# A change to a kernel

A Trainium2 kernel in raw Bass. Each change is traced through the code before it is run; then its result is given, and at the end why.

## The inputs

From the reference program:

~~~python
D_MODEL = 1024
BATCH = 1
SEQ = 512
DEPTH = 1
N_META = 16
HEAD_DIM = 64
SWA_Q_HEADS = D_MODEL // (2 * HEAD_DIM)
SWA_KV_HEADS = max(SWA_Q_HEADS // 4, 1)
SWA_GROUP = SWA_Q_HEADS // SWA_KV_HEADS
FOX_HEADS = D_MODEL // (2 * HEAD_DIM)
SWA_Q_W = SWA_Q_HEADS * HEAD_DIM
SWA_KV_W = SWA_KV_HEADS * HEAD_DIM
FOX_W = FOX_HEADS * HEAD_DIM
D_MIX = SWA_Q_W + FOX_W
OFF_QA = SWA_Q_W
OFF_KA = OFF_QA + SWA_KV_W
OFF_VA = OFF_KA + SWA_KV_W
OFF_QB = OFF_VA + FOX_W
OFF_KB = OFF_QB + FOX_W
OFF_VB = OFF_KB + FOX_W
D_PROJ = OFF_VB + FOX_HEADS
WINDOW = 128
BLOCK = 128
N_BUCKETS = 32
MAX_DISTANCE = 128
D_FF = -(-8 * D_MODEL // (3 * 256)) * 256
EPS = 1e-6
NEG_INF = -1e30
DEPTH_2 = 2
CONF_WIDTH = 512
CONF_KERNEL = 31
SC_WIDTH = 512
SC_KERNEL = 3
MLA_HEADS = 8
QK_NOPE = 64
QK_ROPE = 32
V_HEAD = 64
Q_LORA = 384
KV_LORA = 256
MLA_WIDTH = MLA_HEADS * V_HEAD
ROPE_THETA = 10000.0
Q_BLOCK = 128
N_BRANCH = 3
LN_EPS = 1e-5
RMS_EPS = 1e-6
ADA_SCALE = 0.5
def setup_inputs(seed=0):
    out = dict(first_inputs(seed))
    for name, value in second_inputs(seed + 1).items():
        if name != "x":
            out[name + "_2"] = value
    return out
def setup_inputs(seed=0):
    import zlib
    import numpy as np
    out = dict(_drawn_inputs(seed))
    spreads = {}
    factors = {'sinks': 8.0,
     'b_ada_2': 4.742,
     'conv_a_w_2': 3.335,
     'conv_a_b_2': 8.0,
     'ln_a_g_2': 8.0,
     'ln_a_b_2': 8.0,
     'w_a_out_2': 3.112,
     'q_norm_g_2': 8.0,
     'kv_norm_g_2': 8.0,
     'w_uq_2': 8.0,
     'w_ukv_2': 5.327,
     'w_c_out_2': 5.282}
    for name, (base, spread) in spreads.items():
        noise = np.random.default_rng([zlib.crc32(name.encode()), seed]).standard_normal(out[name].shape)
        drawn = base * np.exp(spread * noise) if base else spread * noise
        out[name] = __import__('jax').numpy.asarray(drawn.astype(out[name].dtype))
    for name, factor in factors.items():
        out[name] = (out[name] * factor).astype(out[name].dtype)
    return out
~~~

## The kernel

This version passes the check below. Parts that the changes do not touch are left out, as marked.

~~~python
import math
from contextlib import ExitStack
import numpy as np
import concourse.bass as bass
from concourse import mybir
ALU = mybir.AluOpType
ACT = mybir.ActivationFunctionType
AX = mybir.AxisListType
F32 = mybir.dt.float32
F32R = mybir.dt.float32r
I32 = mybir.dt.int32
P = 128
T = 512
NM = 16
D = 1024
KD = D // P
DH = 64
HEADS = 8
FF = 2816
KF = FF // P
NB = T // P
LAYERS = 2
# ... lines 23 to 26 left out
MLA_SCALE = (64 + 32) ** -0.5
# ... lines 28 to 31 left out
SLOT = 2048
NBUF = 3
# ... lines 34 to 38 left out
N_SLOTS = SLOTS1 + LAYERS * SLOTS2
ROW_W, ROW_M = 384, 272
ROW = ROW_W + ROW_M
V_BADA, V_CAW = 0, 24
V_CAB = V_CAW + KC * TAPS
V_LAG, V_LAB = V_CAB + KC, V_CAB + 2 * KC
# ... lines 45 to 54 left out
    def add(self, k=1):
        self.n += k
# ... lines 57 to 64 left out
class Chain:
    def __init__(self, eng, sem, base=0):
        self.eng, self.sem, self.base, self.n = eng, sem, base, 0
# ... lines 68 to 73 left out
    def link(self, ins):
        self.need(self.mark(ins))
TF1, TF2 = 3 + NB + 1 + 3 + 6 + 6 + KF + 2 * KD - 1, 68
FILL1 = (5 + 3 + 4 + 4 + KF + 1, 4 + 3 + 4 + 4 + KF + 1)
# ... lines 78 to 90 stand in the diff
Q2_TILES, QA_TILES, OF_TILES = 2, 4, 8
DENSE_STEPS = KD * (Q2_TILES + QA_TILES) + 4 * OF_TILES
# ... lines 93 to 102 left out
def tiles_ended(j):
    return [dense_step(i)[0] for i in range(dense_until(j - 1), dense_until(j))
            if dense_step(i)[1] == dense_step(i)[2] - 1]
# ... lines 106 to 127 left out
def program(nc, a, out):
    ctx = ExitStack()
    with ctx:
        base = (nc.sbuf_base + 31) // 32 * 32
        at = [base]
        def sb_at(name, shape, dt, offset):
            assert offset + 4 * int(np.prod(shape[1:])) <= nc.sbuf_usable_end // 32 * 32, name
            return nc.alloc_sbuf_tensor_at(name, shape, dt, offset=offset)
        def sb(name, shape, dt=F32, offset=None):
            if offset is not None:
                at[0] = offset
            t = sb_at(name, shape, dt, at[0])
            at[0] += (4 * int(np.prod(shape[1:])) + 31) // 32 * 32
            return t
        def sem(name):
            return ctx.enter_context(nc.semaphore(name))
        h = sb("h", [P, KD, T])
        o_xh = at[0]
        Xh1 = sb("Xh1", [P, KD, NM + T], F32R)
        Xh = sb_at("Xh", [P, KD, T], F32R, o_xh)
        o_xl = at[0]
        Xl1 = sb("Xl1", [P, KD, NM + T], F32R)
        Xf1 = sb_at("Xf1", [P, KD, NM + T], F32, o_xl)
# ... lines 151 to 153 left out
        w_raw = sb("w_raw", [P, NBUF, SLOT])
# ... lines 155 to 157 left out
        ident = sb("ident", [P, P])
        ones = sb("ones", [P, P])
        mask = sb("mask", [P, NM + 384 + P])
        vec1 = sb("vec1", [P, 4 * KD])
        vec2 = sb("vec2", [P, LAYERS, NV2])
        ropec = sb("ropec", [P, 4])
        ada = sb("ada", [P, LAYERS * 24])
        eps = sb("eps", [P, 2])
        pos = sb_at("pos", [P, T], I32, at[0])
        rope_q = sb("rope_q", [P, T])
# ... lines 168 to 174 stand in the diff
        rinv = sb("rinv", [P, 4])
        esink = sb("esink", [P, 4])
# ... lines 177 to 181 left out
        bfb = sb("bfb", [P, 8])
# ... lines 183 to 185 left out
        ntab = sb("ntab", [33, 8])
# ... lines 187 to 191 left out
        Qb = sb("Qb", [P, HEADS, T])
        Qa = sb("Qa", [P, 4, T])
        o_kb = at[0]
        Kb = sb("Kb", [P, HEADS, NM + T])
        o_ka = at[0]
        at[0] += 4 * (NM + T)
        V = sb("V", [P, NB, 640])
        Vm = sb("Vm", [P, 640])
        y1 = sb_at("y1", [P, KD, T], F32, o_qb)
# ... lines 201 to 216 left out
        tabb_hi = sb("tabb_hi", [33, HEADS, P], F32R, offset=o_p)
        o_hot = at[0]
        onehot = sb("onehot", [33, ROW])
        onehot_r = sb_at("onehot_r", [33, ROW], F32R, o_hot)
        tabb_lo = sb("tabb_lo", [33, HEADS, P], F32R)
        assert at[0] <= o_end
        cum_tri = sb("cum_tri", [P, NM + T], offset=o_end)
# ... lines 224 to 230 stand in the diff
        fx = sb("fx", [P, NB + 1, 8])
        fa = sb("fa", [P, NB + 1, 8])
        ls = sb("ls", [P, NB + 1, 8])
        Ka = [sb_at("Ka0", [P, NM + T], F32, o_ka), sb("Ka1", [P, NM + T])]
# ... lines 235 to 287 left out
        def bank(b, n=T, p0=0, p1=P, c0=0):
            return ps[p0:p1, b * T + c0:b * T + c0 + n]
        def vec(L, c):
            return vec2[:, bass.ds(L, 1), c]
        B_O, B_ST = 6, 7
        def sum_banks(L, c):
            return (3, 4) if c == 0 else (0, 1) if L + 1 < LAYERS else (2, 5)
        def spread_banks(L, c):
            return (B_O, B_ST) if c == 0 else (0, 1) if L + 1 < LAYERS else (3, 4)
        LAT_BANK = (2, 3, 4, 5, 0, 6)
        VC_BANK = (4, 5, 0, 1)
        consts_in = sem("consts_in")
# ... lines 300 to 305 stand in the diff
        w_landed = [sem(f"w_landed{i}") for i in range(NBUF)]
        w_hi_done = sem("w_hi_done")
        w_lo_done = sem("w_lo_done")
        tile_full = sem("tile_full")
        slot_done = sem("slot_done")
        bank_read = [sem("bank_read0"), sem("bank_read1")]
        sq_ready = sem("sq_ready")
        sq_added = sem("sq_added")
        sum_full = sem("sum_full")
        factor_done = sem("factor_done")
        r_spread = sem("r_spread")
# ... lines 317 to 326 left out
        rt_done = sem("rt_done")
        t_ready = sem("t_ready")
        hi_done = sem("hi_done")
        lo_done = sem("lo_done")
        dve_own = sem("dve_own")
        act_own = sem("act_own")
# ... lines 333 to 340 stand in the diff
        f_biased = sem("f_biased")
        f_log = sem("f_log")
# ... lines 343 to 348 left out
        va_turned = sem("va_turned")
        v_read = sem("v_read")
        rows_out = sem("rows_out")
        pads_zero = sem("pads_zero")
        rows_zero = sem("rows_zero")
        sink_done = sem("sink_done")
        tabb_done = sem("tabb_done")
# ... lines 356 to 402 left out
        scratch = nc.dram_tensor("bias_scratch", (HEADS, P * ROW + ROW), F32, kind="Internal").ap()
        block = ctx.enter_context(nc.Block())
        N_CONST = 6
# ... lines 406 to 415 stand in the diff
            for c in range(2):
                for i in range(4):
                    sp.wait_ge(ln_out, KD * c + 2 * i + 2)
                    sp.dma_start(out[:, 2 * i:2 * i + 2, HC * c:HC * (c + 1)],
                                 h[:, 2 * i:2 * i + 2, HC * c:HC * (c + 1)]).then_inc(out_done, 16)
            sp.wait_ge(out_done, 128)
        @block.gpsimd
        def _(pool):
            pool.dma_start(ident[:, :], a["ident"]).then_inc(first_in, 16)
            pool.dma_start(vec1[:, :], a["vec1"]).then_inc(first_in, 16)
            for i, pad in enumerate((Vm[:, :], PTm[:, :, :], Ka[0][DH:P, :], Ka[1][0:DH, :], Kb[DH:P, :, :])):
# ... lines 427 to 433 stand in the diff
            pool.dma_start(bfb[:, :], a["b_forget"].partition_broadcast(P)).then_inc(consts_in, 16)
            pool.dma_start(sinkb[:, :], a["sinks"].partition_broadcast(P)).then_inc(consts_in, 16)
            pool.dma_start(pos[:, :], a["positions"].partition_broadcast(P)).then_inc(pos_in, 16)
            def add_up(n, norm, tiles):
                if not (isinstance(norm, int) and norm == 0):
                    pool.wait_ge(consts_in, 16 * N_CONST)
                    pool.wait_ge(sum_full, norm)
                (first, s0, c0), (second, s1, c1) = tiles[:2]
                pool.wait_ge(s0, c0)
# ... lines 443 to 450 left out
            for i in range(2):
                heads = slice(HEADS // 2 * i, HEADS // 2 * (i + 1))
# ... lines 453 to 457 left out
            def skew(dst, c0, n):
                src = scratch[:, c0:c0 + P * (ROW - 1)].rearrange("h (p r) -> p h r", r=ROW - 1)[:, :, 0:n]
# ... lines 460 to 502 left out
        def _(pe):
# ... lines 504 to 508 left out
            def mm3(o_, whi, wlo, xhi, xlo, start, stop):
                nc.tensor.matmul(o_, whi, xhi, start=start, stop=False)
                nc.tensor.matmul(o_, whi, xlo, start=False, stop=False)
                return nc.tensor.matmul(o_, wlo, xhi, start=False, stop=stop)
# ... lines 513 to 537 left out
            def token_sums(norm, n_added, late, b):
                pe.wait_ge(sq_added, n_added)
                if norm:
                    pe.wait_ge(rt_done, norm)
                for t in range(NB):
                    last = nc.tensor.matmul(bank(b, 1, c0=t), acc[:, t * P:(t + 1) * P], ones[:, 0:1], start=t == 0,
                                            stop=not late and t == NB - 1)
                for i in late:
                    pe.wait_ge(sq_ready, KD * norm + i + 1)
                    for t in range(NB):
                        last = nc.tensor.matmul(bank(b, 1, c0=t), sq[:, i % 2, t * P:(t + 1) * P], ones[:, 0:1],
                                                start=False, stop=i == KD - 1 and t == NB - 1)
                last.then_inc(sum_full, 1)
            def spread(n, b):
                pe.wait_ge(factor_done, n)
                for t in range(NB):
                    last = nc.tensor.matmul(bank(b, P, c0=P * t), ri[:, t:t + 1].to_broadcast([P, P]), ident[:, :],
                                            start=True, stop=True)
                last.then_inc(r_spread, 1)
            def bias_row(hd):
                if hd:
                    pe.wait_ge(brow_done, hd)
                else:
                    pe.wait_ge(v_read, 1)
                    pe.wait_ge(tabb_done, 1)
                for o_, c in ((bank(4, ROW_W), slice(0, ROW_W)), (bank(5, ROW_M), slice(ROW_W, ROW))):
                    nc.tensor.matmul(o_, tabb_hi[:, hd, :], onehot_r[:, c], start=True, stop=False)
                    last = nc.tensor.matmul(o_, tabb_lo[:, hd, :], onehot_r[:, c], start=False, stop=True)
                last.then_inc(brow_full, 1)
            HALF = (NM + T) // 2
# ... lines 568 to 630 stand in the diff
                    if g == 3 and t % 2 == 0:
                        pe.wait_ge(bank_read[t // 2], fills.f[t // 2].val())
                    for kk in range(4):
                        k = 4 * (g - 3) + kk
                        whi, wlo = w(g, kk * T, T)
                        c = slice(NM + t * P, NM + (t + 1) * P)
                        last = mm3(bank(t), Xh1[:, k, c], Xl1[:, k, c],
                                   whi, wlo, k == 0, k == KD - 1)
                    if g == 4:
                        last.then_inc(tile_full, 1)
# ... lines 641 to 674 left out
            def swa_scores(j):
                i, kv = (j - FOX_BATCHES) // 4, j % 2
# ... lines 677 to 708 left out
            def values(j):
# ... lines 710 to 716 left out
                heads = []
# ... lines 718 to 905 left out
            def half_sum(L, c, i):
# ... lines 907 to 923 left out
                if i in (3, 4):
                    pe.wait_ge(sq_ready, SQ1 + SQUARES2 * (L + 1) - 6 + 2 * c + i)
                    last = block_sums(var_bank, sq[:, i - 3, :], c, False, i == 4)
                    if i == 4:
                        last.then_inc(sum_full, 1)
            def block_spread(b, col, c):
                for t in range(2):
                    last = nc.tensor.matmul(bank(b, P, c0=P * t), col[:, 2 * c + t:2 * c + t + 1].to_broadcast([P, P]),
                                            ident[:, :], start=True, stop=True)
                return last
            def mean_spread(L, c):
# ... lines 935 to 941 stand in the diff
                G = SLOTS1 + SLOTS2 * L
# ... lines 943 to 1022 left out
                for hd in range(HEADS):
                    for b in range(NB):
                        if hd:
                            pe.wait_ge(pt2_done, U0 + (NB * (hd - 1) + b + 1))
                        rows, keys = slice(b * P, (b + 1) * P), slice(0, P * (b + 1))
# ... lines 1028 to 1119 left out
        def _(sc):
            def act_(o_, i_, f, **kw):
                return nc.scalar.activation(o_, i_, f, **kw)
# ... lines 1123 to 1129 stand in the diff
                last = act_(w_hi[:, g % NBUF, c], w_raw[:, g % NBUF, c], ACT.Copy)
                last.then_inc(w_hi_done, 4 if part is None else 1)
            def square(src, n, k, width=D):
                if not (isinstance(n, int) and n < 2):
                    sc.wait_ge(sq_added, n - 1)
                act_(sq[:, k % 2, :], src, ACT.Square, scale=width ** -0.5).then_inc(sq_ready, 1)
            def root(norm, e=0):
                sc.wait_ge(sum_full, norm + 1)
                act_(R[:, :], bank(B_ST), ACT.Sqrt, bias=eps[:, e:e + 1]).then_inc(rt_done, 1)
            def hi(dst, n, k, src=None):
                sc.wait_ge(t_ready, n + 1)
                act_(dst, tmp[:, k % 2, :] if src is None else src, ACT.Copy).then_inc(hi_done, 1)
            def full(tf, g, last):
                if last:
                    sc.wait_ge(slot_done, g + 1)
                else:
                    tf.add()
# ... lines 1147 to 1153 stand in the diff
            def bias_row(hd):
                sc.wait_ge(brow_full, hd + 1)
                act_(brow[:, hd, 0:ROW_W], bank(4, ROW_W), ACT.Copy)
                act_(brow[:, hd, ROW_W:ROW], bank(5, ROW_M), ACT.Copy).then_inc(brow_done, 1)
            def token_root(norm, b):
                sc.wait_ge(sum_full, norm + 1)
# ... lines 1160 to 1181 stand in the diff
            sc.wait_ge(pads_zero, 5)
            for kv in range(2):
                r = slice(DH * kv, DH * (kv + 1))
# ... lines 1185 to 1190 stand in the diff
            slot_hi(2)
# ... lines 1192 to 1242 stand in the diff
                sc.wait_ge(max_done, j + 1)
                if j >= 2:
                    sc.wait_ge(t_full, j - 1)
                if j >= FOX_BATCHES:
                    i = batch_head(j) - HEADS
# ... lines 1248 to 1250 left out
                for i, (_, n, c0, r0) in enumerate(batch_columns(j)):
                    act_(Pr[:, j % 2, r0:r0 + n], ps[:, base + c0:base + c0 + n], ACT.Exp, scale=-1.0,
                         bias=nmax[:, k0 + i:k0 + i + 1], accum_out=rsum[:, k0 + i:k0 + i + 1]).then_inc(exp_done, 1)
            def turned_copy(j):
# ... lines 1255 to 1259 left out
                act_(PT[:, j % 2, 0:n], ps[:, c + 2 * P:c + 2 * P + n], ACT.Copy)
                act_(PTm[0:NM, j % 2, :], ps[0:NM, c:c + 2 * P], ACT.Copy).then_inc(pt_done, 1)
            def out_hi(i):
                sc.wait_ge(pv_done, 2 * (i + 1))
                if i == 4:
# ... lines 1265 to 1279 stand in the diff
            for j in range(BATCHES):
                if j % 2:
# ... lines 1282 to 1294 left out
            for s in range(S_OW, S_GU):
                for j in range(4):
# ... lines 1297 to 1302 left out
                    if n == 6:
                        slot_hi(S_GU + 1)
            token_root(1, B_ST)
            for j in range(KD):
                sc.wait_ge(t_ready, KD + j + 1)
                act_(Xh[:, j, :], h[:, j, :], ACT.Identity, scale=vec1[:, 2 * KD + j:2 * KD + j + 1]
                     ).then_inc(hi_done, 1)
# ... lines 1310 to 1316 stand in the diff
            def down_hi(q):
                if q >= 2:
                    sc.wait_ge(slot_done, q + (S_DOWN - 1))
                for kk in range(2):
                    act_(act_h[:, 2 * (q % 2) + kk, :], act[:, 2 * q + kk, :], ACT.Copy).then_inc(ah_done, 1)
# ... lines 1322 to 1337 left out
            def down_square(j, c):
                cs = slice(HC * c, HC * (c + 1))
                if c == 0:
                    full(tf, SLOTS1 - 1, False)
                    src = bank(j, HC)
                else:
# ... lines 1344 to 1347 left out
                    src = y[:, j, cs]
# ... lines 1349 to 1391 left out
            for L in range(LAYERS):
# ... lines 1393 to 1512 left out
                for s in range(4):
# ... lines 1514 to 1521 left out
                    if s == 1:
# ... lines 1523 to 1525 left out
                        for t in range(KC):
                            sc.wait_ge(ln_mid, KC * L + (t + 1))
                            act_(cacc[:, t, :], cacc[:, t, :], ACT.Silu, scale=vec(L, V_LAG + t),
                                 bias=vec(L, V_LAB + t)).then_inc(ya_act, 1)
# ... lines 1530 to 1555 left out
                def half_x(j, c):
# ... lines 1557 to 1561 left out
                    else:
                        sc.wait_ge(x_norm, 2 * KD * (L + 1) + (KD * c + j + 1))
                        for dst in (Xf, Xh):
                            last = act_(dst[:, j, cs], h[:, j, cs], ACT.Identity, scale=lnp[:, 0, j:j + 1],
                                        bias=lnp[:, 1, j:j + 1])
# ... lines 1567 to 1599 left out
        def _(ve):
            own = Chain(ve, dve_own)
            def tt(o_, a_, b_, op):
                return nc.vector.tensor_tensor(o_, a_, b_, op)
            def ts(o_, a_, s1, s2, op0, op1=None):
                return nc.vector.tensor_scalar(o_, a_, s1, s2, op0, op1) if op1 is not None else \
                    nc.vector.tensor_scalar(o_, a_, s1, s2, op0)
            def stt(o_, a_, s_, b_, op0, op1):
                return nc.vector.scalar_tensor_tensor(o_, a_, s_, b_, op0, op1)
            def slot_lo(g, part=None):
                if g >= N_SLOTS:
                    return
                ve.wait_ge(w_hi_done, 4 * g + (4 if part is None else part + 1))
                c = slice(0, SLOT) if part is None else slice(part * SLOT // 4, (part + 1) * SLOT // 4)
                last = tt(w_lo[:, g % NBUF, c], w_raw[:, g % NBUF, c], w_hi[:, g % NBUF, c], ALU.subtract)
                last.then_inc(w_lo_done, 4 if part is None else 1)
            def rest(n, k, xh, xl, src=None):
                ve.wait_ge(hi_done, n + 1)
                tt(xl, tmp[:, k % 2, :] if src is None else src, xh, ALU.subtract).then_inc(lo_done, 1)
# ... lines 1619 to 1635 left out
            def full(tf, g, last):
                if last:
                    ve.wait_ge(slot_done, g + 1)
                else:
                    tf.add()
                    ve.wait_ge(tile_full, tf.val())
            tf = Tally()
            nc.vector.memset(eps[:, 0:1], 1e-6)
            nc.vector.memset(eps[:, 1:2], 1e-5)
            nc.vector.memset(ones[:, :], 1.0).then_inc(init_done, 1)
            nc.vector.memset(fx[:, NB, :], 0.0)
            ve.wait_ge(init_done, 1)
# ... lines 1648 to 1714 stand in the diff
            for part in (TWO_PI_1, TWO_PI_2, TWO_PI_3):
                own.link(stt(ang, cnt, -part, ang, ALU.mult, ALU.add))
            own.link(ts(ang, ang, ropec[:, 2:3], 3.1415925, ALU.add, ALU.min))
            ts(ang, ang, -3.1415925, None, ALU.max).then_inc(ang_done, 1)
            ve.wait_ge(cum_full, 1)
            nc.vector.tensor_copy(cum[:, 0:NM], bank(B_O, NM, 0, 8))
            own.link(nc.vector.tensor_copy(cum[:, NM:NM + T], bank(B_ST, T, 0, 8)))
            ts(ncum[:, 0:NM], cum[:, 0:NM], -1.0, None, ALU.mult).then_inc(cum_done, 1)
            ts(ncum[:, NM:NM + T], cum[:, NM:NM + T], -1.0, None, ALU.mult).then_inc(cum_done, 1)
            ve.wait_ge(rows_zero, 1)
            nc.vector.memset(Qb[64:66, :, :], 1.0).then_inc(rows_out, 1)
# ... lines 1726 to 1737 stand in the diff
                ve.wait_ge(s_full, j + 1)
                for i, (b, n, c0, _) in enumerate(batch_columns(j)):
                    if j < FOX_BATCHES:
                        add, first = mask[:, 384 - P * b:384 - P * b + n], 3e38
                    else:
                        hd = batch_head(j) - HEADS
# ... lines 1744 to 1765 left out
            def out_lo(i):
                ve.wait_ge(o_hi, i + 1)
                tt(ol[i], bank(B_O + i % 2), oh[i], ALU.subtract).then_inc(o_lo, 1)
            maxima(0)
            for j in range(BATCHES):
                normed(j)
                if j + 1 == FOX_BATCHES:
                    ve.wait_ge(bias_in, 64)
# ... lines 1774 to 1779 stand in the diff
                    out_lo(j // 4 - 1)
            out_lo(7)
            def add_y_square(j):
                ve.wait_ge(sq_ready, KD + j + 1)
                if j == 1:
                    ve.wait_ge(sum_full, 1)
                    tt(acc[:, :], sq[:, 0, :], sq[:, 1, :], ALU.add).then_inc(sq_added, 2)
                else:
                    ve.wait_ge(sq_added, KD + j)
                    tt(acc[:, :], acc[:, :], sq[:, j % 2, :], ALU.add).then_inc(sq_added, 1)
# ... lines 1790 to 1803 left out
            def raw_rest(j):
                ve.wait_ge(hi_done, KD + j + 1)
                stt(Xl[:, j, :], h[:, j, :], vec1[:, 2 * KD + j:2 * KD + j + 1], Xh[:, j, :], ALU.mult, ALU.subtract
                    ).then_inc(lo_done, 1)
            def add_square(j):
                ve.wait_ge(sq_ready, 2 * KD + j + 1)
                if j == 1:
                    tt(acc[:, :], sq[:, 0, :], sq[:, 1, :], ALU.add).then_inc(sq_added, 2)
                elif j > 1:
                    ve.wait_ge(sq_added, 2 * KD + j)
# ... lines 1814 to 1820 stand in the diff
                if j:
                    raw_rest(j - 1)
# ... lines 1823 to 1899 left out
            def down_roots(c):
                two = slice(2 * c, 2 * c + 2)
                ve.wait_ge(rt_done, 4 + c)
                nc.vector.reciprocal(ri[:, two], rs[:, two]).then_inc(factor_done, 1)
# ... lines 1904 to 1910 stand in the diff
                tt(h[:, j, cs], h[:, j, cs], tmp[:, j % 2, cs], ALU.add).then_inc(x_norm, 1)
            def down_rest(j, c):
                x_rest(KD * c + j, j, slice(HC * c, HC * (c + 1)))
# ... lines 1914 to 1961 left out
            for L in range(LAYERS):
                own = Chain(ve, dve_own, OWN1 + OWN2 * L)
# ... lines 1964 to 2024 left out
                def conv_taps(n):
                    for t, k in taps[:n]:
                        src = ain[:, t, k:k + T]
# ... lines 2028 to 2334 left out
    heads = [np.concatenate([r(DH * i, DH), r(DH * (4 + i), DH)]) for i in range(4)]
    pair(w_in, qa + heads[0], qa + heads[1])
    pair(w_in, qa + heads[2], qa + heads[3])
    rows = np.concatenate([r(512, 512)] + heads)
    for r0 in (0, 512):
        for half in range(2):
# ... lines 2341 to 2385 left out
        for half in range(2):
# ... lines 2387 to 2401 left out
    arrays["wf"] = _tile(x["w_in"][0], np.arange(2304, 2312))
# ... lines 2403 to 2428 left out
~~~

## The check

Each version is built for the chip and then run in the instruction-level simulator with its race detector on. The run must end, and the outputs must be finite and agree with the reference within bounds. A version can fail by a data race, a semaphore race, a deadlock, NaN or inf, wrong values, a read of memory that it has not written, or a refusal by the build. The simulator fills memory that was never written with NaN and refuses most reads of bytes that still belong to an earlier tile.

## Change 1, to the kernel above

~~~diff
--- before.py
+++ after.py
@@ -78,13 +78,13 @@
 FILL2 = 56
 EARLY = KD // 2
 SQ1, SQ2 = 5 * KD, 5 + 2 * KC + EARLY + KD
-SPREADS1 = 5
+SPREADS1, FACTORS1 = 4, 5
 SQUARES2 = 5 + KC + KD + 2
 NORM1, NORM2 = 5, 7
 SP1, SP2 = 2 * KD, 5 + 3 * KC + KD
 HC = T // 2
 SUM_ORDER = (0, 1, 2, 5, 3, 4)
-OWN1, OWN2 = 130, 195
+OWN1, OWN2 = 129, 195
 BATCHES = 2 * HEADS * 2
 FOX_BATCHES = BATCHES // 2
 S_Q2, S_QA, S_OF, S_OW = 6, 7, 9, 11
@@ -168,7 +168,9 @@
         o_sq = at[0]
         sq = sb("sq", [P, 2, T])
         acc = sb("acc", [P, T])
+        o_r = at[0]
         R = sb("R", [P, T])
+        Rx = sb_at("Rx", [P, NM + T], F32, o_r - 4 * NM)
         tmp = sb("tmp", [P, 2, T])
         nmax = sb("nmax", [P, 4])
         rsum = sb("rsum", [P, 4])
@@ -224,7 +226,7 @@
         metaT = sb("metaT", [P, KD, NM])
         sqm = sb("sqm", [P, KD, NM])
         accm = sb("accm", [P, NM])
-        Rm = sb("Rm", [P, NM])
+        ri1 = sb("ri1", [P, NB + 1])
         wf = sb("wf", [P, KD, 8])
         wf_hi = sb("wf_hi", [P, KD, 8], F32R)
         wf_lo = sb("wf_lo", [P, KD, 8], F32R)
@@ -300,6 +302,12 @@
         tables_in = sem("tables_in")
         first_in = sem("first_in")
         meta_in = sem("meta_in")
+        wf_in = sem("wf_in")
+        w0_in = [sem(f"w0_in{i}") for i in range(4)]
+        meta_hi = sem("meta_hi")
+        meta_lo = sem("meta_lo")
+        ri_done = sem("ri_done")
+        ka_copied = sem("ka_copied")
         logits_full = sem("logits_full")
         logits_read = sem("logits_read")
         x_in = [sem(f"x_in{i}") for i in range(4)]
@@ -333,8 +341,6 @@
         init_done = sem("init_done")
         meta_sq = sem("meta_sq")
         meta_sum = sem("meta_sum")
-        meta_full = sem("meta_full")
-        meta_rt = sem("meta_rt")
         wf_ready = sem("wf_ready")
         wf_split = sem("wf_split")
         f_full = sem("f_full")
@@ -406,10 +412,12 @@
         @block.sync
         def _(sp):
             for i in range(4):
+                quarter = slice(i * SLOT // 4, (i + 1) * SLOT // 4)
                 sp.dma_start(h[:, 2 * i:2 * i + 2, :], a["xT"][:, 2 * i:2 * i + 2, :]).then_inc(x_in[i], 16)
+                sp.dma_start(w_raw[:, 0, quarter], a["w"][0, :, quarter]).then_inc(w0_in[i], 16)
             def load(g):
                 sp.dma_start(w_raw[:, g % NBUF, :], a["w"][g, :, :]).then_inc(w_landed[g % NBUF], 16)
-            for g in range(N_SLOTS):
+            for g in range(1, N_SLOTS):
                 if g >= NBUF:
                     sp.wait_ge(slot_done, g - NBUF + 1)
                 load(g)
@@ -427,7 +435,7 @@
                 if i:
                     pool.wait_ge(pads_zero, i)
                 nc.gpsimd.memset(pad, 0.0).then_inc(pads_zero, 1)
-            pool.wait_ge(x_in[3], 16)
+            pool.wait_ge(w0_in[3], 16)
             for dst, src in ((mask, "mask"), (vec2, "vec2"), (ropec, "ropec"), (cum_tri, "cum_tri")):
                 view = dst[:, :, :] if len(dst.shape) == 3 else dst[:, :]
                 pool.dma_start(view, a[src]).then_inc(consts_in, 16)
@@ -568,63 +576,64 @@
             def joined(k, half):
                 c = slice(HALF * half, HALF * (half + 1))
                 return Xh1[:, k, c], Xl1[:, k, c]
-            def keys_tile(g, j, first_row):
+            def keys_tile(g, j, rows, last_row):
                 wait_fill(fills, j)
                 for k in range(KD):
-                    if k == 4:
-                        bias_row(first_row)
+                    if k in rows:
+                        bias_row(rows[k])
                     whi, wlo = w(g, k * 2 * P + j * P)
                     for half in range(2):
                         last = mm3(bank(2 * j + half, HALF), whi, wlo, *joined(k, half), k == 0, k == KD - 1)
                 last.then_inc(tile_full if j == 0 else slot_done, 1)
-                bias_row(first_row + 1)
+                bias_row(last_row)
             pe.wait_ge(init_done, 1)
             def warm_up(n, b):
                 for _ in range(n):
                     nc.tensor.matmul(bank(b, P), ones[:, :], ones[:, :], start=True, stop=True)
-            warm_up(16, 4)
-            pe.wait_ge(meta_sum, 1)
-            nc.tensor.matmul(bank(B_O, NM), ones[:, :], accm[:, :], start=True, stop=True).then_inc(meta_full, 1)
-            warm_up(8, 4)
-            token_sums(0, KD, (), B_ST)
-            warm_up(2, 4)
-            spread(1, 5)
-            warm_up(6, 4)
+            def first_sums():
+                pe.wait_ge(meta_sum, 1)
+                nc.tensor.matmul(bank(5, NM), ones[:, :], accm[:, :], start=True, stop=True)
+                pe.wait_ge(sq_added, KD)
+                nc.tensor.matmul(bank(4), ones[:, :], acc[:, :], start=True, stop=True).then_inc(sum_full, 1)
+            warm_up(14, 4)
             fills = Fills()
             for b in range(2):
                 fills.take(b)
             for k in range(KD):
                 pe.wait_ge(lo_done, k + 1)
                 split_ready(0, k // 2)
-                for j in range(2):
+                for j, half in ((0, 1), (1, 1), (0, 0), (1, 0)):
+                    if k == 0 and (j, half) == (0, 0):
+                        pe.wait_ge(meta_lo, 1)
                     whi, wlo = w(0, k * 2 * P + j * P)
-                    for half in range(2):
-                        last = mm3(bank(2 * j + half, HALF), whi, wlo, *joined(k, half), k == 0, k == KD - 1)
-                    if k == KD - 1:
+                    last = mm3(bank(2 * j + half, HALF), whi, wlo, *joined(k, half), k == 0, k == KD - 1)
+                    if k == KD - 1 and half == 0:
                         last.then_inc(tile_full if j == 0 else slot_done, 1)
             pe.wait_ge(wf_split, 1)
-            pe.wait_ge(meta_rt, 1)
             for half in range(2):
                 for k in range(KD):
+                    if half == 0 and k == 4:
+                        first_sums()
                     last = mm3(bank(B_O + half, HALF, 0, 8), wf_hi[:, k, :], wf_lo[:, k, :], *joined(k, half),
                                k == 0, k == KD - 1)
             last.then_inc(logits_full, 1)
+            pe.wait_ge(rt_done, 1)
             pe.wait_ge(va_copied, 1)
             for t in range(NB):
                 nc.tensor.transpose(bank(4, P, c0=P * t), va[:, NM + t * P:NM + (t + 1) * P], ident[:, :])
             nc.tensor.transpose(bank(5, P, 0, NM), va[:, 0:NM], ident[:, :]).then_inc(va_turned, 1)
             split_ready(1)
-            keys_tile(1, 0, 0)
+            keys_tile(1, 0, {}, 0)
             pe.wait_ge(logits_read, 1)
             for t in range(NB):
                 nc.tensor.transpose(bank(B_O, 8, c0=32 + 8 * t), cum[:, NM + t * P:NM + (t + 1) * P],
                                     ident[0:8, 0:8])
             nc.tensor.transpose(bank(B_O, 8, 0, NM, c0=32 + 8 * NB), cum[:, 0:NM], ident[0:8, 0:8]
                                 ).then_inc(f_full, 1)
-            keys_tile(1, 1, 2)
+            keys_tile(1, 1, {4: 1}, 2)
             split_ready(2)
-            keys_tile(2, 0, 4)
-            keys_tile(2, 1, 6)
+            keys_tile(2, 0, {4: 3}, 4)
+            keys_tile(2, 1, {3: 5, 6: 6}, 7)
             for g in (3, 4):
                 split_ready(g)
                 for t in range(NB):
@@ -935,7 +944,7 @@
                 pe.wait_ge(delta_done, 2 * L + c + 1)
                 block_spread(spread_banks(L, c)[0], delta, c).then_inc(m_spread, 1)
             def factor_spread(L, c):
-                pe.wait_ge(factor_done, SPREADS1 + 2 * L + c + 1)
+                pe.wait_ge(factor_done, FACTORS1 + 2 * L + c + 1)
                 block_spread(spread_banks(L, c)[1], ri, c).then_inc(r_spread, 1)
             for L in range(LAYERS):
                 fills = Fills(FILL1[0] + FILL2 * L, FILL1[1] + FILL2 * L)
@@ -1123,7 +1132,10 @@
             def slot_hi(g, part=None):
                 if g >= N_SLOTS:
                     return
-                sc.wait_ge(w_landed[g % NBUF], 16 * (g // NBUF + 1))
+                if g:
+                    sc.wait_ge(w_landed[g % NBUF], 16 * (g // NBUF + (1 if g % NBUF else 0)))
+                else:
+                    sc.wait_ge(w0_in[part], 16)
                 if g >= NBUF:
                     sc.wait_ge(slot_done, g - NBUF + 1)
                 c = slice(0, SLOT) if part is None else slice(part * SLOT // 4, (part + 1) * SLOT // 4)
@@ -1147,7 +1159,7 @@
                     sc.wait_ge(tile_full, tf.val())
             tf = Tally()
             sc.dma_start(metaT[:, :, :], a["metaT"]).then_inc(meta_in, 16)
-            sc.dma_start(wf[:, :, :], a["wf"]).then_inc(meta_in, 16)
+            sc.dma_start(wf[:, :, :], a["wf"]).then_inc(wf_in, 16)
             sc.dma_start(tab[0:32, :], a["rel_bias"]).then_inc(tables_in, 16)
             sc.dma_start(tab[32:33, :], a["outside"]).then_inc(tables_in, 16)
             sc.dma_start(onehot[:, :], a["onehot"]).then_inc(tables_in, 16)
@@ -1160,22 +1172,28 @@
                 act_(rs[:, :], bank(b, NB), ACT.Sqrt, bias=eps[:, 0:1]).then_inc(rt_done, 1)
             sc.wait_ge(init_done, 1)
             act_(warm[:, :], eps[:, 0:1], ACT.Sqrt)
-            for j in range(KD):
+            sc.wait_ge(first_in, 32)
+            def gained_hi(j):
                 sc.wait_ge(x_in[j // 2], 16)
-                square(h[:, j, :], j, j)
-                if j == 1:
-                    sc.wait_ge(meta_in, 32)
+                act_(Xh1[:, j, NM:NM + T], h[:, j, :], ACT.Identity, scale=vec1[:, j:j + 1]).then_inc(hi_done, 1)
+            def x_square(j):
+                act_(y1[:, j, :], h[:, j, :], ACT.Square, scale=D ** -0.5).then_inc(sq_ready, 1)
+            for i in range(4):
+                gained_hi(2 * i)
+                slot_hi(0, i)
+                gained_hi(2 * i + 1)
+                if i == 0:
+                    sc.wait_ge(t_ready, KD)
+                    act_(Xh1[:, :, 0:NM], Xf1[:, :, 0:NM], ACT.Copy).then_inc(meta_hi, 1)
                     act_(sqm[:, :, :], metaT[:, :, :], ACT.Square, scale=D ** -0.5).then_inc(meta_sq, 1)
+                elif i == 1:
+                    sc.wait_ge(wf_in, 16)
                     act_(wf_hi[:, :, :], wf[:, :, :], ACT.Copy).then_inc(wf_ready, 1)
-                if j == 5:
-                    sc.wait_ge(meta_full, 1)
-                    act_(Rm[:, :], bank(B_O, NM), ACT.Sqrt, bias=eps[:, 0:1]).then_inc(meta_rt, 1)
-            slot_hi(0, 0)
-            token_root(0, B_ST)
-            for part in range(1, 4):
-                slot_hi(0, part)
-            for j in range(KD):
-                hi(Xh1[:, j, :], j, j, Xf1[:, j, :])
+                    x_square(0)
+                elif i == 2:
+                    x_square(1)
+            for j in range(2, KD):
+                x_square(j)
             slot_hi(1)
             HALF = (NM + T) // 2
             full(tf, 0, False)
@@ -1185,6 +1203,9 @@
                 act_(Ka[kv][r, 0:HALF], bank(0, HALF, DH * kv, DH * (kv + 1)), ACT.Copy)
                 last = act_(Ka[kv][r, HALF:2 * HALF], bank(1, HALF, DH * kv, DH * (kv + 1)), ACT.Copy)
             last.then_inc(bank_read[0], 1)
+            sc.wait_ge(sum_full, 1)
+            act_(Rx[:, NM:NM + T], bank(4), ACT.Sqrt, bias=eps[:, 0:1])
+            act_(Rx[:, 0:NM], bank(5, NM), ACT.Sqrt, bias=eps[:, 0:1]).then_inc(rt_done, 1)
             full(tf, 0, True)
             act_(va[:, 0:HALF], bank(2, HALF), ACT.Copy).then_inc(bank_read[1], 1)
             act_(va[:, HALF:2 * HALF], bank(3, HALF), ACT.Copy).then_inc(va_copied, 1)
@@ -1192,51 +1213,31 @@
             sc.wait_ge(logits_full, 1)
             act_(cum[:, 0:HALF], bank(B_O, HALF, 0, 8), ACT.Copy)
             act_(cum[:, HALF:2 * HALF], bank(B_ST, HALF, 0, 8), ACT.Copy).then_inc(logits_read, 1)
-            def keys_read(s, j):
-                full(tf, s, j == 1)
-                for e in range(2):
-                    hd = 4 * (s - 1) + 2 * j + e
-                    for half in range(2):
-                        last = act_(Kb[0:DH, hd, HALF * half:HALF * (half + 1)],
-                                    bank(2 * j + half, HALF, DH * e, DH * (e + 1)), ACT.Copy)
-                last.then_inc(bank_read[j], 1)
             bias_row(0)
-            keys_read(1, 0)
-            bias_row(1)
+            tf.add(2)
             sc.wait_ge(f_biased, 2)
             act_(fa[:, :, :], fx[:, :, :], ACT.Abs).then_inc(act_own, 1)
             sc.wait_ge(act_own, 1)
             act_(fa[:, :, :], fa[:, :, :], ACT.Exp, scale=-1.0).then_inc(act_own, 1)
             sc.wait_ge(act_own, 2)
             act_(fa[:, :, :], fa[:, :, :], ACT.Ln, bias=ones[:, 0:1]).then_inc(f_log, 1)
+            bias_row(1)
             bias_row(2)
-            keys_read(1, 1)
-            bias_row(3)
             slot_hi(3)
-            bias_row(4)
-            keys_read(2, 0)
-            bias_row(5)
-            bias_row(6)
-            keys_read(2, 1)
-            bias_row(7)
+            for hd in range(3, HEADS):
+                bias_row(hd)
             slot_hi(4)
             slot_hi(5)
             sc.wait_ge(ang_done, 1)
             act_(rope_q[:, :], sq[:, 0, :], ACT.Sin).then_inc(rope_done, 1)
             tf.add(NB)
             sc.wait_ge(slot_done, 5)
-            act_(Vm[0:NM, P:P + T], bank(4, T, 0, NM), ACT.Copy).then_inc(bank_read[0], 1)
-            def queries_read(hd0, b):
-                for e in range(2):
-                    last = act_(Qb[0:DH, hd0 + e, :], bank(b, T, DH * e, DH * (e + 1)), ACT.Copy, scale=-0.125)
-                last.then_inc(bank_read[b], 1)
+            sc.wait_ge(ri_done, NB + 1)
+            act_(Vm[0:NM, P:P + T], bank(4, T, 0, NM), ACT.Identity, scale=ri1[0:NM, NB:NB + 1]
+                 ).then_inc(bank_read[0], 1)
             slot_hi(6)
-            sc.wait_ge(rows_out, 1)
-            for j in range(2):
-                full(tf, 5, j == 1)
-                queries_read(2 * j, j)
-                if j == 0:
-                    slot_hi(7)
+            slot_hi(7)
+            tf.add(1)
             def exps(j):
                 k0 = 2 * (j % 2)
                 base = 2 * T * (1 + j % 2)
@@ -1265,15 +1266,12 @@
                     sc.wait_ge(slot_done, S_OF)
                 act_(oh[i], bank(B_O + i % 2), ACT.Copy).then_inc(o_hi, 1)
             def dense_read(t):
-                last = t % 2 == 1 if t < Q2_TILES + QA_TILES else (t - Q2_TILES - QA_TILES) % 4 == 3
-                g = S_Q2 + t // 2 if t < Q2_TILES + QA_TILES else S_OF + (t - Q2_TILES - QA_TILES) // 4
-                full(tf, g, last)
-                if t < Q2_TILES:
-                    queries_read(4 + 2 * t, t % 2)
-                elif t < Q2_TILES + QA_TILES:
-                    act_(Qa[:, t - Q2_TILES, :], bank(t % 2), ACT.Copy, scale=-0.125).then_inc(bank_read[t % 2], 1)
-                else:
-                    act_(y1[:, t - Q2_TILES - QA_TILES, :], bank(t % 2), ACT.Copy).then_inc(bank_read[t % 2], 1)
+                if t < Q2_TILES + QA_TILES:
+                    tf.add(1 if t % 2 == 0 else 0)
+                    return
+                t -= Q2_TILES + QA_TILES
+                full(tf, S_OF + t // 4, t % 4 == 3)
+                act_(y1[:, t, :], bank(t % 2), ACT.Copy).then_inc(bank_read[t % 2], 1)
             sc.wait_ge(aug_in, 32)
             act_(warm[:, :], eps[:, 0:1], ACT.Exp)
             exps(0)
@@ -1310,7 +1308,7 @@
                 square(h[:, j, :], 2 * KD + j, j)
             slot_hi(S_GU + 2)
             token_root(2, B_ST)
-            sc.wait_ge(r_spread, 3)
+            sc.wait_ge(r_spread, 2)
             act_(R[:, :], bank(B_O), ACT.Copy).then_inc(r_copied, 1)
             sc.wait_ge(c_in, 16)
             act_(cact[:, :], cact[:, :], ACT.Silu).then_inc(cact_done, 1)
@@ -1648,67 +1646,99 @@
             def token_roots(norm):
                 ve.wait_ge(rt_done, norm + 1)
                 nc.vector.reciprocal(ri[:, :], rs[:, :]).then_inc(factor_done, 1)
+            def gained_rest(j):
+                ve.wait_ge(hi_done, j + 1)
+                stt(Xl1[:, j, NM:NM + T], h[:, j, :], vec1[:, j:j + 1], Xh1[:, j, NM:NM + T], ALU.mult, ALU.subtract
+                    ).then_inc(lo_done, 1)
+            ve.wait_ge(first_in, 32)
+            ve.wait_ge(meta_in, 16)
+            gains = vec1[:, 0:KD].rearrange("p (k o) -> p k o", o=1).to_broadcast([P, KD, NM])
+            tt(Xf1[:, :, 0:NM], metaT[:, :, :], gains, ALU.mult).then_inc(t_ready, KD)
+            for i in range(4):
+                gained_rest(2 * i)
+                slot_lo(0, i)
+                if i == 0:
+                    ve.wait_ge(meta_hi, 1)
+                    tt(Xl1[:, :, 0:NM], Xf1[:, :, 0:NM], Xh1[:, :, 0:NM], ALU.subtract).then_inc(meta_lo, 1)
+                gained_rest(2 * i + 1)
+                if i == 1:
+                    ve.wait_ge(meta_sq, 1)
+                    nc.vector.tensor_reduce(accm[:, :], sqm[:, :, :].rearrange("p k t -> p t k"), AX.X, ALU.add
+                                            ).then_inc(meta_sum, 1)
+            ve.wait_ge(wf_ready, 1)
+            tt(wf_lo[:, :, :], wf[:, :, :], wf_hi[:, :, :], ALU.subtract).then_inc(wf_split, 1)
             for j in range(1, KD):
                 ve.wait_ge(sq_ready, j + 1)
                 if j == 1:
-                    tt(acc[:, :], sq[:, 0, :], sq[:, 1, :], ALU.add).then_inc(sq_added, 2)
-                    ve.wait_ge(meta_sq, 1)
-                    nc.vector.tensor_reduce(accm[:, :], sqm[:, :, :].rearrange("p k t -> p t k"), AX.X, ALU.add
-                                            ).then_inc(meta_sum, 1)
+                    tt(acc[:, :], y1[:, 0, :], y1[:, 1, :], ALU.add).then_inc(sq_added, 2)
                 else:
                     ve.wait_ge(sq_added, j)
-                    tt(acc[:, :], acc[:, :], sq[:, j % 2, :], ALU.add).then_inc(sq_added, 1)
-            ve.wait_ge(wf_ready, 1)
-            tt(wf_lo[:, :, :], wf[:, :, :], wf_hi[:, :, :], ALU.subtract).then_inc(wf_split, 1)
-            ve.wait_ge(first_in, 32)
-            ve.wait_ge(meta_rt, 1)
-            own.link(nc.vector.reciprocal(Rm[:, :], Rm[:, :]))
-            for j in range(KD):
-                last = stt(Xf1[:, j, 0:NM], metaT[:, j, :], vec1[:, j:j + 1], Rm[:, :], ALU.mult, ALU.mult)
-            token_roots(0)
-            for part in range(2):
-                slot_lo(0, part)
-            ve.wait_ge(r_spread, 1)
-            for j in range(KD):
-                stt(Xf1[:, j, NM:NM + T], h[:, j, :], vec1[:, j:j + 1], bank(5), ALU.mult, ALU.mult).then_inc(t_ready, 1)
-                if j:
-                    rest(j - 1, 0, Xh1[:, j - 1, :], Xl1[:, j - 1, :], src=Xf1[:, j - 1, :])
-                if 1 <= j < 3:
-                    slot_lo(0, j + 1)
-            rest(KD - 1, 0, Xh1[:, KD - 1, :], Xl1[:, KD - 1, :], src=Xf1[:, KD - 1, :])
+                    tt(acc[:, :], acc[:, :], y1[:, j, :], ALU.add).then_inc(sq_added, 1)
             slot_lo(1)
+            ve.wait_ge(rt_done, 1)
+            nc.vector.reciprocal(Rx[:, :], Rx[:, :]).then_inc(factor_done, 1)
+            ve.wait_ge(factor_done, 1)
+            for t in range(NB + 1):
+                n, c0 = (P, NM + t * P) if t < NB else (NM, 0)
+                nc.vector.tensor_tensor_reduce(sq[0:n, t // NB, t % NB * P:t % NB * P + n], Rx[0:n, c0:c0 + n], ident[0:n, 0:n], 1.0, 0.0, ALU.mult,
+                                               ALU.add, ri1[0:n, t:t + 1]).then_inc(ri_done, 1)
+            ve.wait_ge(va_turned, 1)
+            ve.wait_ge(pads_zero, 5)
+            ve.wait_ge(ri_done, NB + 1)
+            for t in range(NB):
+                ts(V[:, t, 0:P], bank(4, P, c0=P * t), ri1[:, t:t + 1], None, ALU.mult)
+            ts(Vm[0:NM, 0:P], bank(5, P, 0, NM), ri1[0:NM, NB:NB + 1], None, ALU.mult).then_inc(v_read, 1)
+            def keys_read(s, j):
+                if j == 0:
+                    ve.wait_ge(tile_full, s + 1)
+                else:
+                    ve.wait_ge(slot_done, s + 1)
+                for e in range(2):
+                    hd, r = 4 * (s - 1) + 2 * j + e, slice(DH * e, DH * (e + 1))
+                    for half in range(2):
+                        c = slice(HALF * half, HALF * (half + 1))
+                        last = tt(Kb[0:DH, hd, c], bank(2 * j + half, HALF, r.start, r.stop), Rx[r, c], ALU.mult)
+                last.then_inc(bank_read[j], 1)
+            def queries_read(hd0, b):
+                for e in range(2):
+                    r = slice(DH * e, DH * (e + 1))
+                    last = stt(Qb[0:DH, hd0 + e, :], bank(b, T, r.start, r.stop), -0.125, Rx[r, NM:NM + T],
+                               ALU.mult, ALU.mult)
+                last.then_inc(bank_read[b], 1)
+            HALF = (NM + T) // 2
             ve.wait_ge(tables_in, 16 * 3)
             own.link(ts(ntab[:, :], tab[:, :], -1.0, None, ALU.mult))
             nc.vector.tensor_copy(onehot_r[:, :], onehot[:, :])
-            for hd in range(HEADS):
-                t = ts(tabb_hi[:, hd, :], ones[0:33, :], ntab[:, hd:hd + 1], None, ALU.mult)
-            own.link(t)
-            for hd in range(HEADS):
-                last = stt(tabb_lo[:, hd, :], ones[0:33, :], ntab[:, hd:hd + 1], tabb_hi[:, hd, :],
-                           ALU.mult, ALU.subtract)
-            last.then_inc(tabb_done, 1)
-            ve.wait_ge(va_turned, 1)
-            ve.wait_ge(pads_zero, 5)
-            nc.vector.tensor_copy(V[:, :, 0:P], bank(4).rearrange("p (k q) -> p k q", k=NB))
-            nc.vector.tensor_copy(Vm[0:NM, 0:P], bank(5, P, 0, NM)).then_inc(v_read, 1)
+            heads = ntab[:, :].rearrange("p (h o) -> p h o", o=1).to_broadcast([33, HEADS, P])
+            own.link(nc.vector.tensor_copy(tabb_hi[:, :, :], heads))
+            tt(tabb_lo[:, :, :], heads, tabb_hi[:, :, :], ALU.subtract).then_inc(tabb_done, 1)
+            ve.wait_ge(bank_read[0], 1)
+            for kv in range(2):
+                r = slice(DH * kv, DH * (kv + 1))
+                tt(Ka[kv][r, :], Ka[kv][r, :], Rx[r, :], ALU.mult).then_inc(ka_copied, 1)
+            keys_read(1, 0)
             ve.wait_ge(consts_in, 16 * N_CONST)
             ts(nsink[:, :], sinkb[:, :], -1.0, None, ALU.mult).then_inc(nsink_done, 1)
             slot_lo(2)
             nc.vector.memset(Kb[64:66, :, :], 1.0)
             ve.wait_ge(f_full, 1)
             for t in range(NB):
-                last = tt(fx[:, t, :], bank(B_O, 8, c0=32 + 8 * t), bfb[:, :], ALU.add)
+                last = stt(fx[:, t, :], bank(B_O, 8, c0=32 + 8 * t), ri1[:, t:t + 1], bfb[:, :], ALU.mult, ALU.add)
             last.then_inc(f_biased, 1)
-            tt(fx[0:NM, NB, :], bank(B_O, 8, 0, NM, c0=32 + 8 * NB), bfb[0:NM, :], ALU.add).then_inc(f_biased, 1)
+            stt(fx[0:NM, NB, :], bank(B_O, 8, 0, NM, c0=32 + 8 * NB), ri1[0:NM, NB:NB + 1], bfb[0:NM, :],
+                ALU.mult, ALU.add).then_inc(f_biased, 1)
             ve.wait_ge(f_log, 1)
             stt(ls[:, :, :], fx[:, :, :], 0.0, fa[:, :, :], ALU.min, ALU.subtract).then_inc(ls_done, 1)
+            keys_read(1, 1)
             slot_lo(3)
+            keys_read(2, 0)
+            keys_read(2, 1)
             slot_lo(4)
             slot_lo(5)
             ang, cnt = sq[:, 0, :], sq[:, 1, :]
             ve.wait_ge(pos_in, 16)
-            own.link(nc.vector.tensor_copy(R[:, :], pos[:, :]))
-            own.link(ts(ang, R[:, :], ropec[:, 0:1], None, ALU.mult))
+            own.link(nc.vector.tensor_copy(tmp[:, 1, :], pos[:, :]))
+            own.link(ts(ang, tmp[:, 1, :], ropec[:, 0:1], None, ALU.mult))
             own.link(ts(cnt, ang, 1.0 / (2 * math.pi), ropec[:, 1:2], ALU.mult, ALU.add))
             own.link(ts(cnt, cnt, ROUND, None, ALU.add))
             own.link(ts(cnt, cnt, -ROUND, None, ALU.add))
@@ -1726,12 +1756,28 @@
             for t in range(NB):
                 tf.add()
                 ve.wait_ge(tile_full, 1 + 3 + t)
-                nc.vector.tensor_copy(V[:, t, P:P + T], bank(t)).then_inc(v_read, 1)
+                ts(V[:, t, P:P + T], bank(t), ri1[:, t:t + 1], None, ALU.mult).then_inc(v_read, 1)
             ve.wait_ge(rope_done, 1)
             own.link(ts(rope_q[:, :], rope_q[:, :], ropec[:, 3:4], None, ALU.mult))
             nc.vector.memset(rope_q[0:DH, :], 1.0).then_inc(ada_done, 1)
             slot_lo(6)
+            ve.wait_ge(tile_full, 8)
+            queries_read(0, 0)
             slot_lo(7)
+            ve.wait_ge(slot_done, 6)
+            queries_read(2, 1)
+            def dense_read(t):
+                if t >= Q2_TILES + QA_TILES:
+                    return
+                if t % 2 == 0:
+                    ve.wait_ge(tile_full, 9 + t // 2)
+                else:
+                    ve.wait_ge(slot_done, S_Q2 + t // 2 + 1)
+                if t < Q2_TILES:
+                    queries_read(4 + 2 * t, t % 2)
+                else:
+                    stt(Qa[:, t - Q2_TILES, :], bank(t % 2), -0.125, Rx[:, NM:NM + T], ALU.mult, ALU.mult
+                        ).then_inc(bank_read[t % 2], 1)
             def maxima(j):
                 k0 = 2 * (j % 2)
                 base = 2 * T * (1 + j % 2)
@@ -1774,6 +1820,8 @@
                     ve.wait_ge(nsink_done, 1)
                 if j + 1 < BATCHES:
                     maxima(j + 1)
+                for t in tiles_ended(j):
+                    dense_read(t)
                 if j - 1 in SPLITS:
                     slot_lo(*SPLITS[j - 1])
                 if j % 4 == 1 and j > 4:
@@ -1814,7 +1862,7 @@
                     tt(acc[:, :], acc[:, :], sq[:, j % 2, :], ALU.add).then_inc(sq_added, 1)
             token_roots(1)
             ve.sem_inc(sq_added, 1)
-            ve.wait_ge(r_spread, 2)
+            ve.wait_ge(r_spread, 1)
             for j in range(KD):
                 own.link(stt(tmp[:, j % 2, :], y1[:, j, :], vec1[:, KD + j:KD + j + 1], bank(5), ALU.mult, ALU.mult))
                 tt(h[:, j, :], h[:, j, :], tmp[:, j % 2, :], ALU.add).then_inc(t_ready, 1)
@@ -1904,7 +1952,7 @@
             def down_x(j, c):
                 cs = slice(HC * c, HC * (c + 1))
                 if j == 0:
-                    ve.wait_ge(r_spread, 4 + c)
+                    ve.wait_ge(r_spread, 3 + c)
                 if c == 0 and j % 2 == 0:
                     ve.wait_ge(even_y, j // 2 + 1)
                 own.link(stt(tmp[:, j % 2, cs], y[:, j, cs], vec1[:, 3 * KD + j:3 * KD + j + 1], bank(c, HC), ALU.mult, ALU.mult))
~~~

### Trace

1. Hunks in order.
- Constants: `SPREADS1` 5→4, new `FACTORS1`=5, `OWN1` 130→129.
- `Rx` [P,528] at `o_r - 64` bytes, so over the last 16 columns of `acc` and all of `R`. `Rm` becomes `ri1` [P,5].
- New semaphores `wf_in`, `w0_in[0..3]`, `meta_hi`, `meta_lo`, `ri_done`, `ka_copied`; `meta_full` and `meta_rt` are removed.
- SP: slot 0 loads in quarters, and the loop starts at g=1. Pool waits on `w0_in[3]`.
- PE: `keys_tile` row schedule; `first_sums` into banks 5 and 4; first `spread` removed; waits on `meta_lo` and `rt_done`; `factor_spread` uses `FACTORS1`.
- ACT: `w_landed` counts; `gained_hi`; `x_square` into `y1`; Sqrt into `Rx`; key, query and `Qa` reads removed; `Vm` scaled by `ri1`; `r_spread` 3→2.
- DVE: `gained_rest`; meta split; `acc` sums; reciprocal of `Rx`; `tensor_tensor_reduce` into `sq` and `ri1`; scaled reads of V, Kb, Qb, Qa, Ka, fx; `tabb` by broadcast; `pos` copied into `tmp`; `r_spread` waits lowered by one.

2. Counts.
- `w_landed[0]` misses load 0: g=3 needs 16·(1+0)=16, g=6 needs 32, g=1 needs 16, g=4 needs 32. These match the loads issued.
- One `spread` is gone, and waits 3→2, 2→1 and 4+c→3+c all drop by one.
- `factor_done` keeps its first increment, now from the `Rx` reciprocal, so `FACTORS1`=5 holds.
- One `own.link` (the `Rm` reciprocal) is gone; `tabb` still has two links and `pos` has the same number. 130−1=129.
- `t_ready` gets KD in one increment instead of eight single ones. `hi_done` and `lo_done` still reach 8, and `rt_done` and `sum_full` still get 1.
- ACT `tf`: `add(2)` replaces the two j=0 `keys_read` calls, `add(1)` replaces the slot-5 read, and dense even t adds one each. DVE thresholds: slot 1→2, slot 2→3, V 4..7, slot 5→8, dense 9, 10, 11. All agree.

3. Does `Rx` collide with `acc`? ACT writes `Rx[:, 0:NM]` after `sc.wait_ge(sum_full, 1)`, and that increment rides on the matmul that reads `acc`. The Trainium skill (PSUM) states that matmuls complete in program order, so the bank 5 matmul has also finished. The later `acc` writer `add_y_square` follows the last `Qa` read on DVE, and `Qa` reads only `Rx[:, NM:]`. The last reads of the overlapping columns, `keys_read(2, 1)`, come far earlier in the same queue. The wait on `sum_full` closes the first side and the DVE chain closes the second.

4. Banks 4 and 5. The PE transposes into them wait on `rt_done` 1, raised by the second Sqrt; the first Sqrt (bank 4) precedes it on ACT, whose queue the same page gives as strict FIFO. `bias_row(0)` waits on `v_read` 1, raised by the DVE `Vm` read after the V reads. The rows issued are 0, 1, 2, 3, 4, 5, 6, 7, each once, and each waits on `brow_done` hd.

5. Deadlock walk.
- ACT: `gained_hi(0)`, `slot_hi(0,0)`, `gained_hi(1)`, then `t_ready` 8, which DVE raises first of all. DVE's wait on `meta_hi` follows.
- `first_sums` needs `meta_sum` (DVE, i=1) and `sq_added` 8. The latter needs only the ACT squares, which wait on nothing from PE.
- The ACT Sqrt comes before the `va` copy, and PE needs both before the transposes.
- PE `keys_tile(1,0)` needs the bank reads by ACT, then `bias_row(0)` needs `tabb_done`, which DVE raises before `keys_read(1,0)`.
- `f_full`→`f_biased`→`f_log` sits between ACT `bias_row(0)` and `bias_row(1)`. PE issues row 1 after `f_full`, and row 2 after the `slot_done` that DVE `keys_read(1,1)` awaits.
- No cycle shows in the printed lines. `wait_fill` and `split_ready` are left out.

6. In-place meta split. `Xf1` aliases `Xl1`. DVE writes `Xf1[:, :, 0:NM]` (`t_ready`), ACT reads it (`meta_hi`), and DVE rewrites it after `ve.wait_ge(meta_hi, 1)`. PE half 1 covers columns 264..527, tokens only; half 0 waits on `meta_lo`. `h` reaches DVE through `hi_done`, behind `x_in`; `sqm` reads `metaT` behind `t_ready`, which is behind `meta_in`. Each access has its wait.

7. `y1` as scratch for the squares. `y1` sits at `o_qb`, 8·512 floats per partition, the size of `Qb`, which is the next printed allocation; the line that sets `o_qb` is left out. ACT writes it early. The printed Pool pads are Vm, PTm, Ka0, Ka1 and Kb, none of them in Qb. A `rows_zero` semaphore exists: DVE waits on it before `memset(Qb[64:66, :, :], 1.0)`. Its producer is left out, so whether a zeroing of Qb rows is ordered with the squares cannot be read. This remains open.

8. `Ka` scaling. DVE multiplies `Ka[kv][r, :]` in place after `bank_read[0]` 1, which the last ACT copy raises. That value is first reached by that copy, since DVE's own increments come later. The operands for kv=1 both start at partition 64. The scaling increments `ka_copied`, and no hunk adds a wait on it. Is the PE read in `swa_scores` still ordered? DVE later raises `bank_read` in `keys_read` and `queries_read`, and PE waits on it before the SWA batches. These are later DVE instructions rather than the writer itself. The earlier code relied on the same kind of ordering in places such as the paired copies with one increment; the argument rests on the FIFO statement in step 4. `slot_lo(2)` onward waits on other engines in between. The ordering holds transitively.

9. `ri1` and `sq`. The reduce writes `sq[:,0,0:512]` and `sq[0:16,1,0:16]` after `factor_done` 1, and reads of `ri1` follow `ve.wait_ge(ri_done, NB + 1)` on DVE and the same wait on ACT. `ri1[16:, 4]` is never written, and only `[0:NM]` is read. Each `Rx` partition holds the same row, so the diagonal gives each token's factor. The later `ang` and `cnt` writes to `sq` come after the `ri_done` wait. The five reduces write disjoint ranges. The Trainium skill does not say how the builder treats `tensor_tensor_reduce` with these arguments.

10. Operands. `keys_read` with e=1 reads PSUM partitions 64..127 and `Rx[64:128]` and writes `Kb[0:64]`; this is one PSUM input and one SBUF input. `queries_read` is similar, with an immediate scalar. The Trainium skill (VectorE) says the back end compares start partitions of SBUF inputs only, and there is one here. `heads` and `tabb_hi` both start at partition 0. `tabb_lo` follows `own.link`.

11. Neighbours and removed waits.
- `sc.wait_ge(rows_out, 1)` is gone. The Qb writer is now DVE, after `rows_zero` and after the `y1` sums that `rt_done` covers.
- `keys_read` writes `Kb[0:DH]`, disjoint from the pad.
- Dense `bank_read[t%2]` increments come from DVE for t<6 and from ACT afterwards. PE refills a bank only after the previous read, so they are chained.
- PSUM: DVE reads banks 0–3 while ACT reads 4, 5, 6 and 7. `bank_read[1]` 1 rides on the bank 2 copy, and PE has already waited on `va_copied` for bank 3.
- ACT's `Vm` increment of `bank_read[0]` and DVE `queries_read(0,0)` are ordered through `slot_lo(6)`, which waits on `w_hi_done` from the `slot_hi(6)` that follows the `Vm` read on ACT.

12. Values. The per-token factor moves from before the projection to after it, and the projection is linear, so K, V, Q and the forget logits are unchanged. In fx the factor is applied before the bias.

13. Weighing. No printed line yields a certain fault. The open risks, in order: a race between the `y1` squares and the unseen `rows_zero` producer, the unwaited `ka_copied`, and a builder refusal of the new reduce or broadcast forms. The riskiest visible new access is the `Rx[:, 0:NM]` write over the tail of `acc`, closed by `sc.wait_ge(sum_full, 1)`. The forecast is a pass, with a data race as the likeliest alternative.

Verdict before the run: it passes the check (chance of passing: 57 in 100).

### Result

The version passed the check. It also gave the right result on a Trainium2 chip.

## Why change 1 passed

A near version failed with a data race:

~~~text
RaceCondition: Single-core race (core 0)
WRITE(sq_69) without proper synchronization with prior op WRITE(sq_69) which is DVE instruction #30, but this WRITE is only synchronized with DVE instructions through #29.
Prior Instruction I-11864 : DVE TENSOR_TENSOR_REDUCE wait:S[factor_done]>=1 out=[dt.float32@sq_69_set:[[1024, 128], [1, 128]], dt.float32@ri1_116_set:[[5, 128], [1, 1]]] in=[dt.float32@Rx_72_set+16:[[528, 128], [1, 128]], dt.float32@ident_59_set:[[128, 128], [1, 128]], 0, 1] isa_opcode=174 verify=True op_name=TENSOR_TENSOR_REDUCE rd1_en=True subdim=0 shape=CustomDveShape.TTSS imm2=0.0 row=1 perf_max=0 stateful=False 
[cut]
~~~

From that version to this one:

~~~diff
--- before.py
+++ after.py
@@ -1681,5 +1681,5 @@
             for t in range(NB + 1):
                 n, c0 = (P, NM + t * P) if t < NB else (NM, 0)
-                nc.vector.tensor_tensor_reduce(sq[0:n, 0, 0:n], Rx[0:n, c0:c0 + n], ident[0:n, 0:n], 1.0, 0.0, ALU.mult,
+                nc.vector.tensor_tensor_reduce(sq[0:n, t // NB, t % NB * P:t % NB * P + n], Rx[0:n, c0:c0 + n], ident[0:n, 0:n], 1.0, 0.0, ALU.mult,
                                                ALU.add, ri1[0:n, t:t + 1]).then_inc(ri_done, 1)
             ve.wait_ge(va_turned, 1)
~~~

The per-token factor now applies after the linear projections. The new step is five back-to-back VectorE reduces that pick the diagonal of `Rx` into `ri1` and also write a throw-away tensor into `sq`. No wait stands between them; they only increment `ri_done`.

In the near version all five wrote `sq[0:n, 0, 0:n]`. The message names the prior write as the `TENSOR_TENSOR_REDUCE` with 128 columns of `sq` and input `Rx` at +16, which is trip t=0. The second write is cut from the message. Trip t=0 writes the same range in both versions and only the other trips move, so it is one of trips 1 to 4, synchronized "through #29" while t=0 is #30.

The rule comes from the message: two writes to the same bytes on DVE need a wait or an explicit drain between them, and queue order does not order them. No chip run of the near version is given, so harm on a chip from this discarded output is not shown.

The index `sq[0:n, t // NB, t % NB * P:t % NB * P + n]` gives columns 0, 128, 256 and 384 of plane 0, each 128 wide, and `sq[0:16, 1, 0:16]`, so no two trips overlap. The later `ang` and `cnt` writes follow `ve.wait_ge(ri_done, NB + 1)`.

The trace in hindsight. Step 9 decided it: "The five reduces write disjoint ranges", with the `ri_done` wait before later `sq` writes. At least two statements are false as written, without effect on the result. Step 4 says each bias row waits on `brow_done`, but row 0 waits on `v_read` and `tabb_done` instead. Step 11 gives banks 0 to 3 to DVE and banks 4 to 7 to ACT, but ACT copies `Ka` and `va` out of banks 0 to 3, and DVE reads banks 4 and 5 for `V` and `Vm` and bank 6 for `fx`. Step 5 rested on the left-out `wait_fill` and `split_ready`, step 7 on `o_qb` and the `rows_zero` producer. Steps 3 and 8 leaned on queue order within DVE, which the near version's message does not accept by itself; semaphore waits give the edge: `own.link` within DVE, and for step 8 a PE wait on a later DVE increment, since the message counts synchronization through an instruction number. The result settles the three doubts of step 13 for this run: no race on `y1`, none on the scaled `Ka`, and the builder accepts the reduce and broadcast forms. Step 13 named the `Rx` overlap as riskiest, not the `sq` writes.

To carry over. When a change adds a loop of VectorE instructions with a scratch output and no wait between trips, compute each trip's output range and check that the ranges are disjoint, and that a semaphore wait precedes the next writer of that buffer.
